# A change to a kernel

A Trainium2 kernel in raw Bass. Each change is traced through the code before it is run; then its result is given, and at the end why.

## The inputs

From the reference program:

~~~python
D_MODEL = 2048
BATCH = 1
SEQ = 256
DEPTH = 1
EPS = 1e-6
Q_BLOCK = 128
NEG = -1e30
MLA_HEADS = 8
MLA_Q_RANK = 512
MLA_KV_RANK = 256
MLA_NOPE = 128
MLA_ROPE = 64
MLA_V = 128
ROPE_THETA = 10000.0
NSA_HEADS = 16
NSA_KV_GROUPS = 2
NSA_HPG = NSA_HEADS // NSA_KV_GROUPS
NSA_DK = 64
NSA_DV = 64
CMP_LEN = 32
CMP_STRIDE = 16
CMP_HIDDEN = 256
SEL_LEN = 64
SEL_TOPK = 16
WINDOW = 512
FORCE_BONUS = 1e4
NSA_KV_WIDTH = NSA_KV_GROUPS * (NSA_DK + NSA_DV)
MIX_WIDTH = MLA_HEADS * MLA_V + NSA_HEADS * NSA_DV
MLP_HIDDEN = 4 * D_MODEL
IN_SIZES = (MLA_Q_RANK, MLA_KV_RANK, MLA_ROPE, NSA_HEADS * NSA_DK,
            NSA_KV_WIDTH, NSA_KV_WIDTH, NSA_KV_WIDTH, 3 * NSA_HEADS)
IN_WIDTH = sum(IN_SIZES)
kernel_name = "hybrid_mla_nsa_block"
_drawn_inputs = setup_inputs
def setup_inputs(seed: int = 0) -> dict:
    key = jax.random.key(seed)
    ks = jax.random.split(key, 24)
    f32 = jnp.float32
    def w(k, shape, fan_in):
        return jax.random.normal(k, shape, f32) * (fan_in ** -0.5)
    def gain(k, shape):
        return 1.0 + 0.02 * jax.random.normal(k, shape, f32)
    L = DEPTH
    return {
        "x": jax.random.normal(ks[0], (BATCH, SEQ, D_MODEL), f32),
        "positions": jnp.broadcast_to(jnp.arange(SEQ, dtype=jnp.int32), (BATCH, SEQ)),
        "attn_norm_w": gain(ks[1], (L, D_MODEL)),
        "w_in": w(ks[2], (L, D_MODEL, IN_WIDTH), D_MODEL),
        "mla_q_norm_w": gain(ks[3], (L, MLA_Q_RANK)),
        "mla_w_uq": w(ks[4], (L, MLA_Q_RANK, MLA_HEADS * (MLA_NOPE + MLA_ROPE)), MLA_Q_RANK),
        "mla_kv_norm_w": gain(ks[5], (L, MLA_KV_RANK)),
        "mla_w_ukv": w(ks[6], (L, MLA_KV_RANK, MLA_HEADS * (MLA_NOPE + MLA_V)), MLA_KV_RANK),
        "cmp_pos_k": 0.1 * jax.random.normal(ks[7], (L, CMP_LEN, NSA_DK), f32),
        "cmp_pos_v": 0.1 * jax.random.normal(ks[8], (L, CMP_LEN, NSA_DV), f32),
        "cmp_w1_k": w(ks[9], (L, CMP_LEN * NSA_DK, CMP_HIDDEN), CMP_LEN * NSA_DK),
        "cmp_w2_k": w(ks[10], (L, CMP_HIDDEN, NSA_DK), CMP_HIDDEN),
        "cmp_w1_v": w(ks[11], (L, CMP_LEN * NSA_DV, CMP_HIDDEN), CMP_LEN * NSA_DV),
        "cmp_w2_v": w(ks[12], (L, CMP_HIDDEN, NSA_DV), CMP_HIDDEN),
        "mla_out_norm_w": gain(ks[13], (L, MLA_HEADS * MLA_V)),
        "nsa_out_norm_w": gain(ks[14], (L, NSA_HEADS * NSA_DV)),
        "w_o": w(ks[15], (L, MIX_WIDTH, D_MODEL), MIX_WIDTH),
        "mlp_norm_w": gain(ks[16], (L, D_MODEL)),
        "w_up": w(ks[17], (L, D_MODEL, MLP_HIDDEN), D_MODEL),
        "w_down": w(ks[18], (L, MLP_HIDDEN, D_MODEL), MLP_HIDDEN),
        "final_norm_w": gain(ks[19], (D_MODEL,)),
    }
def setup_inputs(seed=0):
    import zlib
    import numpy as np
    out = dict(_drawn_inputs(seed))
    spreads = {}
    factors = {'mla_q_norm_w': 5.986,
     'mla_kv_norm_w': 3.747,
     'cmp_pos_k': 8.0,
     'mla_out_norm_w': 5.162,
     'nsa_out_norm_w': 5.519,
     'mlp_norm_w': 3.818,
     'final_norm_w': 2.929}
    for name, (base, spread) in spreads.items():
        noise = np.random.default_rng([zlib.crc32(name.encode()), seed]).standard_normal(out[name].shape)
        drawn = base * np.exp(spread * noise) if base else spread * noise
        out[name] = __import__('jax').numpy.asarray(drawn.astype(out[name].dtype))
    for name, factor in factors.items():
        out[name] = (out[name] * factor).astype(out[name].dtype)
    return out
~~~

## The kernel

This version passes the check below. Parts that the changes do not touch are left out, as marked.

~~~python
from contextlib import ExitStack
import numpy as np
import concourse.bass as bass
from concourse import mybir
F32 = mybir.dt.float32
F32R = mybir.dt.float32r
I32 = mybir.dt.int32
ALU = mybir.AluOpType
ACT = mybir.ActivationFunctionType
AX = mybir.AxisListType
P = 128
T, D = 256, 2048
TT = T // P
KT = D // P
EPS = 1e-6
QR, KVR, NOPE, ROPE, MH, MV = 512, 256, 128, 64, 8, 128
NH, NG, DK = 16, 2, 64
CMP_LEN, CMP_STRIDE, CMP_HID = 32, 16, 256
NC = (T - CMP_LEN) // CMP_STRIDE + 1
# ... lines 20 to 41 left out
CMP = (21, 23, 25, 27)
A_IN = (22, 24, 26, 28, 29, 30, 31, 32)
RAW, SPLIT = 4, 2
G = 8
# ... lines 46 to 109 left out
def build(nc, a, out):
    with ExitStack() as ctx:
        def seq(base, *specs):
            made = []
            for name, shape, dt in specs:
                made.append(nc.alloc_sbuf_tensor_at(name, shape, dt, offset=base))
                base += (4 * int(np.prod(shape[1:])) + 31) // 32 * 32
            return (*made, base)
# ... lines 118 to 120 left out
        w_hi, w_lo, raw, F_AT = seq(W_AT, ("w_hi", [P, SPLIT, 2048], F32R), ("w_lo", [P, SPLIT, 2048], F32R),
# ... lines 122 to 141 left out
        s_sum = s_both[:, :, :, 1, :]
# ... lines 143 to 156 left out
        ident, wcols, ones, r1, r1q, rc, rm, rn, ssq, root_w, A_AT = seq(
# ... lines 158 to 177 left out
        k2l, qpe, C_END = seq(L_AT, ("k2l", [P, 4, T], F32R), ("qpe", [P, TT, MH * ROPE], F32))
# ... lines 179 to 181 left out
        qpr, v_sb, Q_AT = seq(C_END, ("qpr", [P, TT, MH * ROPE], F32), ("v_sb", [P, TT, MH * MV], F32))
        assert Q2_END <= C_END + 4 * TT * MH * ROPE
        qh, knT, kpT, kpe, R_AT = seq(
            Q_AT, ("qh", [P, MH, T], F32R), ("knT", [P, MH, T], F32), ("kpT", [P, T], F32R), ("kpe", [P, TT, 2 * ROPE], F32))
        knL, e = seq(Q_AT + 4 * MH * T, ("knL", [P, MH, T], F32R))
# ... lines 187 to 192 left out
        assert e == R_AT
        di, prm0, _ = seq(L_AT, ("di", [P, SEEN], I32), ("prm0", [KT, P], F32))
# ... lines 195 to 208 stand in the diff
        flat = ps[:, :, :].rearrange("p b n -> p (b n)")
        def bank(b, n=512, p0=0, p1=P):
            return ps[p0:p1, b, 0:n]
        def pairs(ap):
            return ap.rearrange("p (k t) -> p k t", k=2)
        def sems(*names):
            return [ctx.enter_context(nc.semaphore(n)) for n in names]
        x_in = sems("x_in0", "x_in1", "x_in2", "x_in3")
        x_first, = sems("x_first")
        raw_in = sems(*[f"raw_in{n}" for n in range(RAW)])
        prm0_in, prm_in, cst_in, w2_in, h_in, fw_in, stored = sems("prm0_in", "prm_in", "cst_in", "w2_in", "h_in", "fw_in", "stored")
        hi_done, half_hi, lo_done, w_used, w_half = sems("hi_done", "half_hi", "lo_done", "w_used", "w_half")
        first_done, head_in, head_hi, head_lo = sems("first_done", "head_in", "head_hi", "head_lo")
        next_in, = sems("next_in")
        act_free, dve_free = sems("act_free", "dve_free")
        pool_c, dve_c = sems("pool_c", "dve_c")
        consts, warm, tables, prm_t, wcols_ok = sems("consts", "warm", "tables", "prm_t", "wcols_ok")
        xt_t, xt_hi, xt_lo, ct_t, ct_hi, ct_lo = sems("xt_t", "xt_hi", "xt_lo", "ct_t", "ct_hi", "ct_lo")
        ssq_ok, rs_ok, ang_ok, sin_ok = sems("ssq_ok", "rs_ok", "ang_ok", "sin_ok")
        c_norm, kpe_ok, qpe_out, qpr_ok, qn_out, kn_out, v_out = sems(
            "c_norm", "kpe_ok", "qpe_out", "qpr_ok", "qn_out", "kn_out", "v_out")
        kv_t, kv_out, qp_t, qp_out, blk_f, blk_hi, blk_ok = sems(
            "kv_t", "kv_out", "qp_t", "qp_out", "blk_f", "blk_hi", "blk_ok")
        v_zero, v_pad, half_ok = sems("v_zero", "v_pad", "half_ok")
        vc_hi, vc_ok = sems("vc_hi", "vc_ok")
        half_lo, = sems("half_lo")
        g_low, g_sum, v_rest = sems("g_low", "g_sum", "v_rest")
        qn_lo, kh_ok, kn_lo, kp_lo, qs_hi, qs_lo = sems("qn_lo", "kh_ok", "kn_lo", "kp_lo", "qs_hi", "qs_lo")
        kd_ok, gexp, gate_ok, q_in, q_hi, q_lo, k_hi, rbc_ok, rr_t, rr_ok = sems(
            "kd_ok", "gexp", "gate_ok", "q_in", "q_hi", "q_lo", "k_hi", "rbc_ok", "rr_t", "rr_ok")
        g_sq, g_in, g_th, g_ok, g_t, g_turned, k_t, k_ok = sems(
            "g_sq", "g_in", "g_th", "g_ok", "g_t", "g_turned", "k_t", "k_ok")
        cs_t, cs_in, cs_sub, cs_exp, pc_ok, cb_ok = sems("cs_t", "cs_in", "cs_sub", "cs_exp", "pc_ok", "cb_ok")
        bias_ok, score_t, score_m, exp_ok, prob_ok, pt_t, pt_out, o_t = sems(
# ... lines 243 to 256 stand in the diff
        win = a["w_in"][0].rearrange("(k p) n -> p k n", p=P)
        uq = a["mla_w_uq"][0].rearrange("(k p) (h e) -> p k h e", p=P, e=NOPE + ROPE)
# ... lines 259 to 262 left out
        dn = a["w_down"][0].rearrange("(g k p) n -> p g k n", p=P, g=G)
# ... lines 264 to 290 left out
        def columns(c, half):
            n = int(np.prod(chunk(c)[1]))
            return (0, n) if half is None else (half * n // 2, (half + 1) * n // 2)
        LOOP0 = MLP0 + 8
        assert raw_slot(LOOP0) == 0 and split_slot(LOOP0) == 0
        def loads(c):
            return sum(len(chunk(k)[0]) for k in range(c % RAW, c + 1, RAW))
        def up_at(g, i):
            return 2 * (8 * g - 8 + i)
# ... lines 300 to 306 stand in the diff
            return 2 * (2 + 8 * (g - 1) + 2 * p + 2 if g else 1 + p // 2)
        def spent(n):
            return LOOP0 + n + 1
        x_rows = a["x"][0].rearrange("(t p) d -> t p d", p=P)
        o_rows = out[0].rearrange("(t p) d -> t p d", p=P)
# ... lines 312 to 318 left out
        def _(sp):
            sp.dma_start(prm0[:, :], a["attn_norm_w"][0].rearrange("(r p) -> r p", p=P)).then_inc(prm0_in, 16)
            def load_x(q):
                for t in range(TT):
                    part = slice(512 * q if q else 256, 512 * q + 512)
                    sp.dma_start(x_sb[:, t, part], x_rows[t][:, part]).then_inc(x_in[q], 16)
            for c in range(LOOP0):
# ... lines 326 to 328 left out
                dst = raw[:, raw_slot(c), 0:b * w].rearrange("p (b w) -> p b w", b=b)
# ... lines 330 to 334 left out
                else:
                    for k, piece in enumerate(src):
                        sp.dma_start(dst[:, k, :].rearrange("p (h e) -> p h e", h=piece.shape[1]), piece)\
                            .then_inc(raw_in[raw_slot(c)], 16)
                if c <= 3:
                    load_x(c)
                if c == RAW - 1:
                    for src, row, n in TABLE:
                        sp.dma_start(prm[row - KT:row - KT + n, :], src).then_inc(prm_in, 16)
                    sp.dma_start(posi[:, :], a["positions"].rearrange("b (t p) -> p (b t)", p=P),
                                  allow_slow_non_contiguous=True).then_inc(cst_in, 16)
                    sp.dma_start(invf[:, :], a["inv_freq"].rearrange("(o d) -> o d", o=1).broadcast_to((P, HALF))).then_inc(cst_in, 16)
                    for twice in range(2):
                        sp.dma_start(w2k[:, :, twice, :], a["cmp_w2_k"][0].rearrange("(k p) n -> p k n", p=P)).then_inc(w2_in, 16)
                    sp.dma_start(w2v[:, :, :], a["cmp_w2_v"][0].rearrange("(k p) n -> p k n", p=P)).then_inc(w2_in, 16)
                if c == WO_M + 4:
                    sp.wait_ge(y_lo, MH)
                    for t in range(TT):
                        sp.dma_start(h_sb[:, t, :], x_rows[t]).then_inc(h_in, 16)
            def place_free(n):
                if n < RAW:
# ... lines 356 to 361 stand in the diff
                sp.dma_start(dst, dn[:, g, k:k + 2, 1024 * half:1024 * half + 1024]).then_inc(raw_in[n % RAW], 16)
            for g in range(1, G):
                for i in range(8):
# ... lines 365 to 386 stand in the diff
                sp.dma_start(o_rows[1][:, part], h_sb[:, 1, part]).then_inc(stored, 16)
            sp.wait_ge(stored, 16 * 6)
        @block.gpsimd
        def _(pool):
            chain = [0]
            def link(ins):
                chain[0] += 1
                ins.then_inc(pool_c, 1)
                pool.wait_ge(pool_c, chain[0])
            link(pool.memset(ident[:, :], 0.0))
            link(pool.affine_select(out=ident[:, :], in_=ident[:, :], compare_op=ALU.not_equal, fill=1.0, base=0,
# ... lines 398 to 443 left out
            for i, off in enumerate((0, 128, 64, 192, 256, 384, 512, 640)):
                src = kv_sb[:, :, off:off + DK].unsqueeze(2).broadcast_to((P, TT, 2, DK))
# ... lines 446 to 467 left out
            for i in range(len(STEPS) + LAG + 1):
# ... lines 469 to 476 left out
                if i == NMLA:
                    pool.wait_ge(w_used, WO_M)
# ... lines 479 to 488 left out
                for u in range(15):
                    if LASTSTEP[u] + LAG + 1 == i:
# ... lines 491 to 496 stand in the diff
                pool.tensor_tensor(h_sb[:, t, 0:1024], h_sb[:, t, 0:1024], fw[:, 0:1024], ALU.mult).then_inc(weighted, 1)
        def queries(part):
            high = (q2a, q2b)[part // 2][:, :, 2 * (part % 2):2 * (part % 2) + 2, :]
            return high, qfa[:, :, :] if part < 2 else qfb[:, part % 2, :, :]
        def sums_ready(eng, t, group, last):
            if t == 0:
                eng.wait_ge(first_done, group + 1)
            else:
                eng.wait_ge(w_used, last + 1)
        @block.scalar
        def _(act):
# ... lines 508 to 510 left out
            act.activation(sink[:, 0:1], ones[:, :], ACT.Copy).then_inc(warm, 1)
# ... lines 512 to 559 left out
            for t in range(TT):
# ... lines 561 to 563 left out
                for i, (lo, hi) in enumerate(((0, QR), (QR, QR + KVR))):
                    act.wait_ge(ssq_ok, n)
                    n += 1
                    act.activation(sink[:, lo:hi], c_sb[:, t, lo:hi], ACT.Square,
                                   accum_out=ssq[:, 2 + 2 * i + t:3 + 2 * i + t]).then_inc(ssq_ok, 1)
# ... lines 569 to 589 left out
            for i, b0 in ((0, 2), (1, 4)):
# ... lines 591 to 594 left out
                if i:
                    for j in range(2):
                        act.wait_ge(kv_t, 1 + j)
                        src = pairs(bank(6 + j))
# ... lines 599 to 616 left out
            def slot(i):
# ... lines 618 to 634 left out
                for n in range(SOFT[i - 1], SOFT[i - 1] + both) if both else ():
# ... lines 636 to 638 left out
                    act.activation(p[:, P:SEEN], p[:, P:SEEN], ACT.Exp, scale=-1.0, bias=nmax[:, n, 1:2],
                                   accum_out=den[:, n, 1:2]).then_inc(exp_ok, 1)
# ... lines 641 to 645 left out
            for kind, i in PLAN:
# ... lines 647 to 685 left out
                elif kind == "c":
                    act.wait_ge(q_in, i + 1)
                    high, full = queries(i)
                    for e in range(2):
                        r = slice(64 * e, 64 * e + 64)
                        act.activation(high[r, e, :, :], full[r, :, :], ACT.Copy).then_inc(q_hi, 1)
            def turned_hi(k):
                act.wait_ge(ht_t, k + 1)
                act.activation(xT[:, 0, k, :], bank(4 + k % 4, T), ACT.Copy,
# ... lines 695 to 699 left out
            def weights_hi(n, g, i, c0, done):
                act.wait_ge(raw_in[n % RAW], landed(n))
                if n < RAW:
                    act.wait_ge(w_used, LOOP0 - 1 + n % 2)
                act.activation(high4[:, n % RAW, c0:2048], raw[:, n % RAW, c0:2048], ACT.Copy).then_inc(done, 1)
# ... lines 705 to 717 stand in the diff
                act.wait_ge(ready, count)
                act.activation(hid[:, blocks, :], hid[:, blocks, :], ACT.Relu).then_inc(hid_ok, 1)
                act.wait_ge(hid_ok, 2 * n - 1)
                act.activation(hid[:, blocks, :], hid[:, blocks, :], ACT.Square).then_inc(hid_ok, 1)
            def first_copy(half):
                act.wait_ge(w_used, MLP0 + 4 + 4 * half)
                b = 4 * half
                act.activation(hid[:, b:b + 4, :], ps[:, b:b + 4, 0:T], ACT.Copy).then_inc(up_half, 1)
            def up_copy(g, i):
                act.wait_ge(w_used, spent(up_at(g, i)))
# ... lines 728 to 733 stand in the diff
                act.activation(hidT[:, 2 * p:2 * p + 2, :, 0, :].rearrange("p k t n -> p (k t) n"),
                               hid[:, 2 * p:2 * p + 2, :].rearrange("p k (t n) -> p (k t) n", t=TT), ACT.Copy).then_inc(hd_hi, 1)
            def tile_sums_hi(g, p):
                act.wait_ge(s_ok, 3 * (4 * g + p + 1))
                act.activation(s_part[:, p, :, 0, :], s_sum[:, p, :, :], ACT.Copy).then_inc(s_hi, 1)
            for c in range(MLP0 + 1, LOOP0):
# ... lines 740 to 743 left out
                if c in (MLP0 + 3, MLP0 + 4):
                    t = c - MLP0 - 3
                    act.wait_ge(ssq_ok, 6 + t)
                    act.activation(sink2[:, :], h_sb[:, t, :], ACT.Square, accum_out=ssq[:, 10 + t:11 + t]).then_inc(ssq_ok, 1)
                if c == MLP0 + 5:
                    first_copy(0)
                if c == MLP0 + 6:
                    square_relu(slice(0, 4), 1, first_sum, 1)
# ... lines 752 to 756 left out
            sums_hi(1, 0)
            down_weights_hi(1, 0)
            first_copy(1)
            up_weights_hi(1, 1)
            square_relu(slice(4, 8), 2, first_sum, 2)
# ... lines 762 to 767 stand in the diff
                        up_weights_hi(g, i + 1)
                    elif g < G - 1:
# ... lines 770 to 785 left out
                    elif g < G - 1:
                        down_weights_hi(g + 1, 0)
# ... lines 788 to 801 stand in the diff
                down_weights_hi(G, j)
            for t in range(TT):
                act.wait_ge(added, t + 1)
                square_sum(t, 0, 1024, 12 + 2 * t, t)
            def square_root(t, last, before):
                act.wait_ge(fsq, before)
                act.wait_ge(rest_ok, t + 1)
                act.activation(rm[:, t:t + 1], ssq[:, last:last + 1], ACT.Sqrt, scale=1.0 / D, bias=ssq[:, 12 + 2 * t:13 + 2 * t])\
                    .then_inc(sqrt_ok, 1)
            act.wait_ge(last_in, 1)
            square_sum(0, 1024, D, 13, 2)
            square_root(0, 13, 3)
            act.wait_ge(root0, 1)
            act.wait_ge(weighted, 1)
            act.activation(h_sb[:, 0, 0:1024], h_sb[:, 0, 0:1024], ACT.Copy, scale=rc[:, 0:1]).then_inc(normed0, 1)
# ... lines 817 to 831 left out
        def _(dve):
            chain = [0]
            def link(ins):
                chain[0] += 1
                ins.then_inc(dve_c, 1)
                dve.wait_ge(dve_c, chain[0])
# ... lines 838 to 938 left out
            for y in range(2):
                for g in range(NG):
                    for half in range(2):
                        src = kcT[:, 2 * y + g, 16 * half:16 * half + 16 * NC].rearrange("p (n k two) -> p k n two", n=NC, two=2)[:, :, :, 0]
# ... lines 943 to 1027 left out
            def mean_square(part, dst):
                dve.wait_ge(ysum_t, part + 1)
                square = ssq[:, 6 + 2 * part:8 + 2 * part]
                sums = ps[:, 7, 256:258] if part else ps[:, 5, 0:TT]
# ... lines 1032 to 1142 left out
            def up_weights_lo(g, i):
                n = up_at(g, i)
                dve.wait_ge(up_hi, 8 * (g - 1) + i + 1)
# ... lines 1146 to 1170 stand in the diff
                dve.wait_ge(hid_ok, hidden_blocks(g, p))
            def hidden_lo(g, p):
                dve.wait_ge(hd_hi, 4 * g + p + 1)
                high, rest = [hidT[:, 2 * p:2 * p + 2, :, part, :].rearrange("p k t n -> p (k t) n") for part in range(2)]
                low(rest, hid[:, 2 * p:2 * p + 2, :].rearrange("p k (t n) -> p (k t) n", t=TT), high).then_inc(hd_lo, 1)
            def hidden_parts(g, p):
                q = 3 * (4 * g + p)
                hidden_ready(g, p)
# ... lines 1179 to 1194 stand in the diff
            def first_add(half):
                dve.wait_ge(up_half, half + 1)
                b, o = 4 * half, hid[:, 4 * half:4 * half + 4, :]
                dve.tensor_tensor(o, ps[:, b:b + 4, T:2 * T], o, ALU.add).then_inc(first_sum, 1)
# ... lines 1199 to 1219 stand in the diff
                    for k in range(4 * (c - MLP0) + 4, 4 * (c - MLP0) + 8):
                        turned_lo(k)
# ... lines 1222 to 1227 left out
            link(dve.tensor_scalar(r1q[:, :], ssq[:, 10:12], 1.0 / D, EPS, ALU.mult, ALU.add))
            link(dve.reciprocal(r1[:, :], r1q[:, :]))
            weight_sums(1, 0)
# ... lines 1231 to 1233 left out
            weight_sums_lo(1, 0)
            first_add(1)
            down_weights_lo(1, 0)
# ... lines 1237 to 1244 stand in the diff
                        up_weights_lo(g, i + 1)
                    elif g < G - 1:
                        up_weights_lo(g + 1, 0)
                    else:
# ... lines 1249 to 1270 stand in the diff
                        down_weights_lo(G, 1)
                    if i >= 5 and g < G - 1:
                        tile_sums_lo(g, i - 5)
            def last_down():
                for t in range(TT):
                    sums_ready(dve, t, 7, LOOP0 + down_at(G, 3))
# ... lines 1277 to 1303 stand in the diff
            def last_add(t, c0, c1):
                o = h_sb[:, t, c0:c1]
                b0 = 2048 + 1024 * t - 1024
                dve.scalar_tensor_tensor(out=o, in0=flat[:, b0 + c0:b0 + c1], scalar=r1[:, t:t + 1], in1=o,
                                         op0=ALU.mult, op1=ALU.add).then_inc(last_in, 1)
            def root(t, part, rest, before, done):
                y, w, minus, half = rc[:, t:t + 1], rc[:, 2 + t:3 + t], root_w[:, t:t + 1], root_w[:, 2 + t:3 + t]
                link(dve.tensor_scalar(half, rest, -0.5, None, ALU.mult))
                dve.wait_ge(fsq, before)
                link(dve.scalar_tensor_tensor(out=minus, in0=part, scalar=-0.5 / D, in1=half, op0=ALU.mult, op1=ALU.add))
# ... lines 1314 to 1316 left out
                dve.scalar_tensor_tensor(out=y, in0=w, scalar=1.5, in1=y, op0=ALU.add, op1=ALU.mult).then_inc(done, 1)
            def last_norm(t, c0, c1):
                o = h_sb[:, t, c0:c1]
                dve.scalar_tensor_tensor(out=o, in0=o, scalar=rc[:, t:t + 1], in1=fw[:, c0:c1],
                                         op0=ALU.mult, op1=ALU.mult).then_inc(normed1, 1)
            dve.wait_ge(first_done, 9)
# ... lines 1323 to 1329 stand in the diff
            root(0, ssq[:, 13:14], ssq[:, 12:13], 3, root0)
            dve.wait_ge(last_t, 1)
# ... lines 1332 to 1338 stand in the diff
            dve.wait_ge(last_t, 3)
            dve.wait_ge(last_in, 3)
            o = h_sb[:, 1, 1792:D]
            dve.scalar_tensor_tensor(out=o, in0=bank(0, 256), scalar=r1[:, 1:2], in1=o, op0=ALU.mult, op1=ALU.add).then_inc(last_in, 1)
            dve.wait_ge(fsq, 4)
            link(dve.scalar_tensor_tensor(out=ssq[:, 14:15], in0=ssq[:, 15:16], scalar=1.0 / D, in1=ssq[:, 14:15],
                                          op0=ALU.mult, op1=ALU.add))
            dve.wait_ge(fsq, 5)
            dve.scalar_tensor_tensor(out=ssq[:, 14:15], in0=ssq[:, 10:11], scalar=1.0 / D, in1=ssq[:, 14:15],
# ... lines 1348 to 1354 left out
        def _(pe):
            def products(slot, shape, stationary, base, start, stop, free=None, only=None, freed=False, by_tile=False, second=None):
                blocks, width = shape
                cols = [(n, min(width, n + 512)) for n in range(0, width, 512)]
                for outer in range(TT if by_tile else blocks):
                    for inner in range(blocks if by_tile else TT):
# ... lines 1361 to 1367 left out
                        first, last = start and b == 0, stop and b == blocks - 1
# ... lines 1369 to 1578 left out
            def slot(i):
# ... lines 1580 to 1596 left out
                if 0 <= j < len(STEPS):
# ... lines 1598 to 1608 left out
                    else:
                        o = bank(7, T)
                        if kind == "mla":
                            first, last = True, True
                            v = [v_sb[:, t, MV * h:MV * h + MV] for t in range(TT)]
                        else:
# ... lines 1615 to 1618 left out
                            first, last = branch == 0 and e == 0, False
# ... lines 1620 to 1623 left out
            def q_products(c, only):
                part, half, s = A_IN.index(c) // 2, A_IN.index(c) % 2, split_slot(c)
# ... lines 1626 to 1643 left out
            for kind, i in PLAN:
# ... lines 1645 to 1652 left out
                elif kind == "w":
                    if i == CMP[0]:
                        pe.wait_ge(blk_ok, 1)
                    y, half, s = CMP.index(i) // 2, CMP.index(i) % 2, split_slot(i)
# ... lines 1657 to 1765 left out
            def up_block(g, i):
                n, q = up_at(g, i), 8 * (g - 1) + i
                s = n % RAW
# ... lines 1769 to 1775 left out
                              start=k == 0, stop=False)
                pe.wait_ge(up_lo, q + 1)
# ... lines 1778 to 1785 stand in the diff
                def tile_sum(part, j):
                    return s_part[:, p, j - 1, part, :]
                def block(part, at):
                    return (high4, low4)[part][:, w, 512 * at:512 * at + 512]
# ... lines 1790 to 1831 stand in the diff
                                c0 = base + 1024 * t + 512 * c
                                v = slice(1024 * b + 512 * c, 1024 * b + 512 * c + 512)
                                pe.matmul(flat[:, c0:c0 + 512], of_hidden(part, 2 * p + b, t), high4[:, w, v],
                                          start=start and b == 0 and part == 0, stop=False)
                    pe.wait_ge(dn_lo, 8 * (g - 1) + i + 1)
                    for b in range(2):
                        for c in range(2):
                            c0 = base + 1024 * t + 512 * c
# ... lines 1840 to 1861 stand in the diff
                    k = 2 * (j - 4) + b
                    o = bank(0, width) if apart else flat[:, HIGH[t] + n0:HIGH[t] + n0 + width]
                    w = slice(1024 * b + n0, 1024 * b + n0 + width)
# ... lines 1865 to 1868 left out
            for j in (6, 7):
                pe.wait_ge(dn_lo, 8 * (G - 1) + j + 1)
                for n0 in (0, 512):
                    m = last_block(0, j, n0)
            m.then_inc(first_done, 1)
            pe.wait_ge(added, 2)
# ... lines 1875 to 1895 left out
~~~

## The check

Each version is built for the chip and then run in the instruction-level simulator with its race detector on. The run must end, and the outputs must be finite and agree with the reference within bounds. A version can fail by a data race, a semaphore race, a deadlock, NaN or inf, wrong values, a read of memory that it has not written, or a refusal by the build. The simulator fills memory that was never written with NaN and refuses most reads of bytes that still belong to an earlier tile.

## Change 1, to the kernel above

~~~diff
--- before.py
+++ after.py
@@ -195,14 +195,18 @@
         x_sb, _ = seq(C_END, ("x_sb", [P, TT, D], F32))
         h_sb, e = seq(Q_AT, ("h_sb", [P, TT, D], F32))
         assert e <= R_AT
-        sink2, e = seq(C_END, ("sink2", [P, D], F32))
+        sink2, e = seq(A_AT + 3 * P + 4 * 3 * 2048, ("sink2", [P, D], F32))
         assert e <= Q_AT
-        hid, acc, T_AT = seq(A_AT, ("hid", [P, 8, T], F32), ("acc", [P, TT, 1024], F32))
+        T_AT = A_AT + 3 * P
         t_low, t_high, e = seq(T_AT, ("t_low", [P, 2, 2048], F32R), ("t_high", [P, 2, 2048], F32R))
+        t_sum, e = seq(T_AT, ("t_sum", [P, 2, 2048], F32))
+        sink3, e = seq(T_AT, ("sink3", [P, 1024], F32))
+        whole, e = seq(T_AT, ("whole", [P, 2, 7, 512], F32))
+        hid, acc, e = seq(T_AT + 4 * 4 * 2048, ("hid", [P, 8, T], F32), ("acc", [P, 1024], F32))
         assert e <= Q_AT
-        t_sum, e = seq(T_AT, ("t_sum", [P, 2, 2048], F32))
-        acc7, e = seq(Q_AT + 4 * TT * D, ("acc7", [P, 7, 512], F32))
+        stage, e = seq(Q_AT + 4 * TT * D, ("stage", [P, 7, 512], F32))
         assert e <= nc.sbuf_usable_end
+        sums = nc.dram_tensor("product_sums", (P, 2, 7, 512), F32, kind="Internal").ap()
         fw, e = seq(X_AT, ("fw", [P, D], F32))
         assert e <= Y_AT
         ps = ctx.enter_context(nc.psum_tensor("ps", [P, 8, 512], F32))
@@ -243,14 +247,14 @@
             "bias_ok", "score_t", "score_m", "exp_ok", "prob_ok", "pt_t", "pt_out", "o_t")
         y_out, y_sq, y_hi, y_lo, sq_sum, ysum_t, ysum_ok, yr_ok, guessed = sems(
             "y_out", "y_sq", "y_hi", "y_lo", "sq_sum", "ysum_t", "ysum_ok", "yr_ok", "guessed")
-        merged, added, weighted, normed0, normed1, fsq, root_ok = sems(
-            "merged", "added", "weighted", "normed0", "normed1", "fsq", "root_ok")
+        merged, added, weighted, normed0, normed1, fsq = sems(
+            "merged", "added", "weighted", "normed0", "normed1", "fsq")
         ht_t, ht_hi, ht_lo, hd_hi, hd_lo = sems("ht_t", "ht_hi", "ht_lo", "hd_hi", "hd_lo")
         up_hi, up_lo, dn_hi, dn_lo, sum_ok, sum_hi, sum_lo = sems(
             "up_hi", "up_lo", "dn_hi", "dn_lo", "sum_ok", "sum_hi", "sum_lo")
         first_sum, up_half, up_sum, hid_ok, s_ok, s_hi, s_lo = sems(
             "first_sum", "up_half", "up_sum", "hid_ok", "s_ok", "s_hi", "s_lo")
-        prod_out, half_t, half_out = sems("prod_out", "half_t", "half_out")
+        prod_out, stage_in, back = sems("prod_out", "stage_in", "back")
         last_t, last_in, weighted0, root0, root1 = sems("last_t", "last_in", "weighted0", "root0", "root1")
         sin_table, = sems("sin_table")
         rest_ok, sqrt_ok, sqrt_table, root_n = sems("rest_ok", "sqrt_ok", "sqrt_table", "root_n")
@@ -300,7 +304,7 @@
         def down_at(g, i):
             return up_at(g, i) + 1 if g < G else up_at(G, 0) + i
         def quad(n):
-            return n % 2 == 1 and n < up_at(G, 0) and n // 2 % 8 < 4
+            return n % 2 == 1 and n < up_at(G, 0)
         def landed(n):
             return 16 * (loads(LOOP0 - RAW + n % RAW) + sum(2 if quad(m) else 1 for m in range(n % RAW, n + 1, RAW)))
         def hidden_blocks(g, p):
@@ -356,6 +360,13 @@
                     sp.wait_ge(lo_done, LOOP0 + n - RAW + 1)
                 else:
                     sp.wait_ge(w_used, spent(n - RAW))
+            def load_quad(g, i):
+                n, half, k = down_at(g, i), i // 4, 2 * (i % 4)
+                place_free(n)
+                dst = raw[:, n % RAW, :].rearrange("p (b n) -> p b n", b=4)
+                for c, into in enumerate((dst[:, 1:3, :], dst[:, 0:4:3, :])):
+                    c0 = 1024 * half + 512 * c
+                    sp.dma_start(into, dn[:, g - 1, k:k + 2, c0:c0 + 512]).then_inc(raw_in[n % RAW], 16)
             def load_down(n, g, k, half):
                 place_free(n)
                 dst = raw[:, n % RAW, :].rearrange("p (a n) -> p a n", a=2)
@@ -365,22 +376,22 @@
                     n = up_at(g, i)
                     place_free(n)
                     sp.dma_start(raw[:, n % RAW, :].rearrange("p (k n) -> p k n", k=KT), upb[:, :, g, i, :]).then_inc(raw_in[n % RAW], 16)
-                    n = down_at(g, i)
-                    if i < 4:
-                        place_free(n)
-                        dst = raw[:, n % RAW, :].rearrange("p (b n) -> p b n", b=4)
-                        for half, into in enumerate((dst[:, 1:3, :], dst[:, 0:4:3, :])):
-                            sp.dma_start(into, dn[:, g - 1, 2 * i:2 * i + 2, 512 * half:512 * half + 512]).then_inc(raw_in[n % RAW], 16)
-                    else:
-                        load_down(n, g - 1, 2 * (i - 4), 1)
+                    load_quad(g, i)
             for j in range(8):
+                if j == 4:
+                    for half in range(2):
+                        sp.wait_ge(stage_in, 32 * (2 * G - 3 + half))
+                        if half:
+                            sp.wait_ge(back, 16)
+                        sp.wait_ge(w_used, spent(down_at(G - 1, 7)))
+                        sp.dma_start(whole[:, half, :, :], sums[:, half, :, :]).then_inc(back, 16)
                 load_down(down_at(G, j), G - 1, 2 * (j % 4), j // 4)
             sp.wait_ge(w_used, spent(up_at(G - 1, 7)))
             sp.dma_start(fw[:, :], a["final_norm_w"].rearrange("(o d) -> o d", o=1).broadcast_to((P, D))).then_inc(fw_in, 16)
             sp.wait_ge(normed0, 1)
             sp.dma_start(o_rows[0][:, 0:1024], h_sb[:, 0, 0:1024]).then_inc(stored, 16)
             sp.wait_ge(normed1, 1)
-            sp.dma_start(o_rows[0][:, 1024:D], acc[:, 0, :]).then_inc(stored, 16)
+            sp.dma_start(o_rows[0][:, 1024:D], acc[:, :]).then_inc(stored, 16)
             for q, (done, count) in enumerate(((normed1, 2), (normed0, 2), (normed1, 3))):
                 sp.wait_ge(done, count)
                 part = (slice(1024, 1280), slice(0, 512), slice(1280, D))[q]
@@ -491,6 +502,20 @@
                         sum_squares(u)
                 if i == LASTSTEP[MH] + LAG + 2:
                     root_of_sums(0, rm[:, :])
+            def add_products(g, half):
+                pool.wait_ge(prod_out, 7 * (2 * (g - 1) + half + 1))
+                for banks in (slice(0, 4), slice(4, 7)):
+                    if g == 1:
+                        pool.dma_start(sums[:, half, banks, :], stage[:, banks, :]).then_inc(stage_in, 16)
+                    else:
+                        pool.dma_start(sums[:, half, banks, :], stage[:, banks, :], accum_op=ALU.add).then_inc(stage_in, 16)
+            for g in range(1, G):
+                for i in range(8):
+                    if i == 0 and g > 1:
+                        add_products(g - 1, 1)
+                    if i == 4:
+                        add_products(g, 0)
+            add_products(G - 1, 1)
             pool.wait_ge(fw_in, 16)
             for t in range(TT):
                 pool.wait_ge(fsq, t + 1)
@@ -705,13 +730,13 @@
             def up_weights_hi(g, i):
                 weights_hi(up_at(g, i), g, i, 0, up_hi)
             def down_weights_hi(g, i):
-                weights_hi(down_at(g, i), g, i, 512 if g < G and i < 4 else 0, dn_hi)
-            def sums_hi(g, p):
-                s = 4 * (g - 1) + p
+                weights_hi(down_at(g, i), g, i, 512 if g < G else 0, dn_hi)
+            def sums_hi(g, i):
+                s = 8 * (g - 1) + i
                 for half in range(2):
                     act.wait_ge(sum_ok, 3 * s + (3 if half else 1))
                     if half == 0 and s >= 2:
-                        act.wait_ge(w_used, spent(down_at((s - 2) // 4 + 1, (s - 2) % 4)))
+                        act.wait_ge(w_used, spent(2 * s - 3))
                     c = slice(1024 * half, 1024 * half + 1024)
                     act.activation(t_high[:, s % 2, c], t_sum[:, s % 2, c], ACT.Copy).then_inc(sum_hi, 1)
             def square_relu(blocks, n, ready, count):
@@ -728,6 +753,13 @@
                 act.wait_ge(hd_lo, 4 * (g - 1) + i // 2 + 1)
                 act.wait_ge(s_ok, 3 * (4 * (g - 1) + i // 2 + 1))
                 act.activation(hid[:, i, :], bank(0, T), ACT.Copy).then_inc(up_half, 1)
+            def products_out(g, half):
+                m = 2 * (g - 1) + half
+                act.wait_ge(w_used, spent(down_at(g, 4 * half + 3)))
+                if m:
+                    act.wait_ge(stage_in, 32 * m)
+                for b in range(1, 8):
+                    act.activation(stage[:, b - 1, :], bank(b), ACT.Copy).then_inc(prod_out, 1)
             def hidden_hi(g, p):
                 act.wait_ge(hid_ok, hidden_blocks(g, p))
                 act.wait_ge(w_used, spent(down_at(g, 4 + p)) if g else MLP0)
@@ -762,6 +794,10 @@
             hidden_hi(0, 2)
             for g in range(1, G):
                 for i in range(8):
+                    if i == 0 and g > 1:
+                        products_out(g - 1, 1)
+                    if i == 4:
+                        products_out(g, 0)
                     if (g, i) == (1, 0):
                         up_copy(1, 0)
                     elif i < 7:
@@ -788,14 +824,15 @@
                     else:
                         down_weights_hi(G, 1)
                     square_relu(slice(i, i + 1), 3 + 8 * (g - 1) + i, up_sum, 8 * (g - 1) + i + 1)
-                    if i < 3:
+                    if i < 7:
                         sums_hi(g, i + 1)
-                    elif i == 7 and g < G - 1:
+                    elif g < G - 1:
                         sums_hi(g + 1, 0)
             def square_sum(t, c0, c1, into, n):
                 if n:
                     act.wait_ge(fsq, n)
-                act.activation(sink2[:, 0:c1 - c0], h_sb[:, t, c0:c1], ACT.Square, accum_out=ssq[:, into:into + 1]).then_inc(fsq, 1)
+                act.activation(sink3[:, 0:c1 - c0], h_sb[:, t, c0:c1], ACT.Square, accum_out=ssq[:, into:into + 1]).then_inc(fsq, 1)
+            products_out(G - 1, 1)
             down_weights_hi(G, 2)
             hidden_hi(G - 1, 3)
             for j in range(3, 8):
@@ -1146,25 +1183,25 @@
                 low(low4[:, n % RAW, :], raw[:, n % RAW, :], high4[:, n % RAW, :]).then_inc(up_lo, 1)
             def down_weights_lo(g, i):
                 n = down_at(g, i)
-                c0 = 512 if g < G and i < 4 else 0
+                c0 = 512 if g < G else 0
                 if c0:
-                    dve.wait_ge(sum_ok, 3 * (4 * (g - 1) + i + 1))
+                    dve.wait_ge(sum_ok, 3 * (8 * (g - 1) + i + 1))
                 dve.wait_ge(dn_hi, 8 * (g - 1) + i + 1)
                 low(low4[:, n % RAW, c0:2048], raw[:, n % RAW, c0:2048], high4[:, n % RAW, c0:2048]).then_inc(dn_lo, 1)
-            def weight_sums(g, p):
-                n, s = down_at(g, p), 4 * (g - 1) + p
+            def weight_sums(g, i):
+                n, s = down_at(g, i), 8 * (g - 1) + i
                 dve.wait_ge(raw_in[n % RAW], landed(n))
                 if s >= 2:
-                    dve.wait_ge(w_used, spent(down_at((s - 2) // 4 + 1, (s - 2) % 4)))
+                    dve.wait_ge(w_used, spent(2 * s - 3))
                 r = raw[:, n % RAW, :].rearrange("p (b n) -> p b n", b=4)
                 o = t_sum[:, s % 2, :].rearrange("p (b n) -> p b n", b=4)
-                dve.tensor_tensor(o[:, 0:2, :], r[:, 0:1, :].broadcast_to((P, 2, 512)), r[:, 1:4:2, :], ALU.subtract).then_inc(sum_ok, 1)
+                dve.tensor_tensor(o[:, 0:2, :], r[:, 0:1, :].broadcast_to((P, 2, 512)), r[:, 1:4:2, :], ALU.add).then_inc(sum_ok, 1)
                 dve.wait_ge(sum_ok, 3 * s + 1)
-                dve.tensor_tensor(o[:, 2, :], r[:, 3, :], o[:, 0, :], ALU.subtract).then_inc(sum_ok, 1)
+                dve.tensor_tensor(o[:, 2, :], o[:, 0, :], r[:, 3, :], ALU.add).then_inc(sum_ok, 1)
                 dve.wait_ge(sum_ok, 3 * s + 2)
-                dve.tensor_tensor(o[:, 3, :], o[:, 2, :], r[:, 2, :], ALU.subtract).then_inc(sum_ok, 1)
-            def weight_sums_lo(g, p):
-                s = 4 * (g - 1) + p
+                dve.tensor_tensor(o[:, 3, :], o[:, 2, :], r[:, 2, :], ALU.add).then_inc(sum_ok, 1)
+            def weight_sums_lo(g, i):
+                s = 8 * (g - 1) + i
                 dve.wait_ge(sum_hi, 2 * s + 2)
                 low(t_low[:, s % 2, :], t_sum[:, s % 2, :], t_high[:, s % 2, :]).then_inc(sum_lo, 1)
             def hidden_ready(g, p):
@@ -1179,16 +1216,16 @@
                 if g < G - 1:
                     dve.wait_ge(w_used, spent(down_at(g, 4 + p)) if g else MLP0)
                     a11, a12 = [hid[:, 2 * p + j, 0:P] for j in range(2)]
-                    a21, a22 = [hid[:, 2 * p + j, P:T] for j in range(2)]
-                    s1, s2, s3, s4 = [s_sum[:, p, j, :] for j in range(4)]
-                    dve.tensor_tensor(s3, a21, a11, ALU.subtract).then_inc(s_ok, 1)
-                    dve.tensor_tensor(s1, a21, a22, ALU.add)
+                    near = hid[:, 2 * p:2 * p + 2, :].rearrange("p k (t n) -> p (k t) n", t=TT)[:, 0:4:3, :]
+                    s3, s1, s2, s4 = [s_sum[:, p, j, :] for j in range(4)]
+                    dve.tensor_tensor(s_sum[:, p, 0:2, :], hid[:, 2 * p:2 * p + 1, P:T].broadcast_to((P, 2, P)), near, ALU.subtract)\
+                        .then_inc(s_ok, 1)
                     dve.wait_ge(s_ok, q + 1)
-                    dve.tensor_tensor(s2, s3, a22, ALU.add).then_inc(s_ok, 1)
+                    dve.tensor_tensor(s2, s1, a11, ALU.subtract).then_inc(s_ok, 1)
                 hidden_lo(g, p)
                 if g < G - 1:
                     dve.wait_ge(s_ok, q + 2)
-                    dve.tensor_tensor(s4, a12, s2, ALU.subtract).then_inc(s_ok, 1)
+                    dve.tensor_tensor(s4, a12, s2, ALU.add).then_inc(s_ok, 1)
             def tile_sums_lo(g, p):
                 dve.wait_ge(s_hi, 4 * g + p + 1)
                 low(s_part[:, p, :, 1, :], s_sum[:, p, :, :], s_part[:, p, :, 0, :]).then_inc(s_lo, 1)
@@ -1199,21 +1236,6 @@
             def up_add(g, i):
                 dve.wait_ge(up_half, 2 + 8 * (g - 1) + i + 1)
                 dve.tensor_tensor(hid[:, i, :], ps[:, 0, T:2 * T], hid[:, i, :], ALU.add).then_inc(up_sum, 1)
-            def products_out(g, banks):
-                dve.wait_ge(w_used, spent(down_at(g, 3)))
-                for b in banks:
-                    o = acc7[:, b - 1, :]
-                    m = dve.tensor_copy(o, bank(b)) if g == 1 else dve.tensor_tensor(o, bank(b), o, ALU.add)
-                    m.then_inc(prod_out, 1)
-            def half_add(g):
-                for t in range(TT):
-                    if t == 0:
-                        dve.wait_ge(half_t, g)
-                    else:
-                        dve.wait_ge(w_used, spent(down_at(g, 7)))
-                    o, src = acc[:, t, :], flat[:, 2048 + 1024 * t:3072 + 1024 * t]
-                    m = dve.tensor_copy(o, src) if g == 1 else dve.tensor_tensor(o, src, o, ALU.add)
-                    m.then_inc(half_out, 1)
             for c in range(MLP0 + 1, LOOP0):
                 split_lo(c)
                 if c <= MLP0 + 2:
@@ -1237,8 +1259,6 @@
             hidden_parts(0, 2)
             for g in range(1, G):
                 for i in range(8):
-                    if i == 4:
-                        products_out(g, (4, 5, 6, 7))
                     if i == 1:
                         hidden_parts(g - 1, 3)
                     if i < 7:
@@ -1249,22 +1269,17 @@
                         down_weights_lo(G, 0)
                     if i == 1:
                         tile_sums_lo(g - 1, 3)
-                    if i == 4:
-                        products_out(g, (1, 2, 3))
                     if i >= 5:
                         hidden_parts(g, i - 5)
                     up_add(g, i)
                     if i == 0 and g == 1:
                         tile_sums_lo(0, 2)
-                    if i < 3:
+                    if i < 7:
                         weight_sums(g, i + 1)
                         down_weights_lo(g, i + 1)
                         weight_sums_lo(g, i + 1)
-                    elif i < 7:
-                        down_weights_lo(g, i + 1)
                     elif g < G - 1:
                         weight_sums(g + 1, 0)
-                        half_add(g)
                         down_weights_lo(g + 1, 0)
                         weight_sums_lo(g + 1, 0)
                     else:
@@ -1277,27 +1292,27 @@
                     o = h_sb[:, t, 0:1024]
                     dve.scalar_tensor_tensor(out=o, in0=flat[:, 1024 * t:1024 * t + 1024], scalar=r1[:, t:t + 1], in1=o,
                                              op0=ALU.mult, op1=ALU.add).then_inc(added, 1)
-            def combine(dst, x, y, op):
-                link(dve.tensor_tensor(acc7[:, dst, :], acc7[:, x, :], acc7[:, y, :], op))
-            def merge(t, c0, c1, src):
-                o = h_sb[:, t, c0:c1]
-                dve.scalar_tensor_tensor(out=o, in0=src, scalar=r1[:, t:t + 1], in1=o, op0=ALU.mult, op1=ALU.add).then_inc(merged, 1)
-            half_add(G - 1)
+            def combine(half, dst, x, y, op):
+                w = whole[:, half, :, :]
+                link(dve.tensor_tensor(w[:, dst, :], w[:, x, :], w[:, y, :], op))
+            def merge(half):
+                dve.wait_ge(back, 16 * (half + 1))
+                for dst, x, y, op in ((1, 0, 1, ALU.add), (0, 0, 5, ALU.add), (6, 6, 0, ALU.subtract), (0, 4, 0, ALU.subtract),
+                                      (2, 0, 2, ALU.add), (3, 3, 6, ALU.subtract), (6, 6, 4, ALU.add)):
+                    combine(half, dst, x, y, op)
+                for n, q in enumerate((1, 2, 3, 6)):
+                    t, c0 = n // 2, 1024 * half + 512 * (n % 2)
+                    o = h_sb[:, t, c0:c0 + 512]
+                    dve.scalar_tensor_tensor(out=o, in0=whole[:, half, q, :], scalar=r1[:, t:t + 1], in1=o, op0=ALU.mult, op1=ALU.add)\
+                        .then_inc(merged, 1)
             hidden_parts(G - 1, 3)
-            down_weights_lo(G, 2)
-            for n, (dst, x, y, op) in enumerate(((1, 0, 1, ALU.add), (0, 0, 5, ALU.add), (6, 0, 6, ALU.add), (0, 0, 4, ALU.add),
-                                                 (2, 0, 2, ALU.add), (3, 6, 3, ALU.subtract), (6, 6, 4, ALU.add))):
-                combine(dst, x, y, op)
-                if n == 3:
-                    down_weights_lo(G, 3)
-            for n, q in enumerate((1, 2, 3, 6)):
-                merge(n // 2, 512 * (n % 2), 512 * (n % 2) + 512, acc7[:, q, :])
-            dve.wait_ge(half_out, 2 * (G - 1))
-            for t in range(TT):
-                merge(t, 1024, D, acc[:, t, :])
-            for j in range(4, 6):
+            for j in range(2, 4):
                 down_weights_lo(G, j)
-            dve.wait_ge(merged, 6)
+            merge(0)
+            down_weights_lo(G, 4)
+            merge(1)
+            down_weights_lo(G, 5)
+            dve.wait_ge(merged, 8)
             last_down()
             for j in range(6, 8):
                 down_weights_lo(G, j)
@@ -1323,7 +1338,7 @@
             last_add(0, 1024, D)
             dve.wait_ge(fw_in, 16)
             dve.wait_ge(last_in, 1)
-            dve.tensor_tensor(acc[:, 0, :], h_sb[:, 0, 1024:D], fw[:, 1024:D], ALU.mult).then_inc(weighted0, 1)
+            dve.tensor_tensor(acc[:, :], h_sb[:, 0, 1024:D], fw[:, 1024:D], ALU.mult).then_inc(weighted0, 1)
             dve.wait_ge(fsq, 2)
             dve.tensor_scalar(ssq[:, 12:13], ssq[:, 12:13], 1.0 / D, EPS, ALU.mult, ALU.add).then_inc(rest_ok, 1)
             dve.wait_ge(rest_ok, 1)
@@ -1332,7 +1347,7 @@
             last_add(1, 1024, 1536)
             dve.wait_ge(root0, 1)
             dve.wait_ge(weighted0, 1)
-            dve.tensor_scalar(acc[:, 0, :], acc[:, 0, :], rc[:, 0:1], None, ALU.mult).then_inc(normed1, 1)
+            dve.tensor_scalar(acc[:, :], acc[:, :], rc[:, 0:1], None, ALU.mult).then_inc(normed1, 1)
             link(dve.tensor_scalar(ssq[:, 14:15], ssq[:, 14:15], 1.0 / D, EPS, ALU.mult, ALU.add))
             dve.wait_ge(last_t, 2)
             last_add(1, 1536, D)
@@ -1778,8 +1793,9 @@
                 for k in range(KT):
                     m = pe.matmul(bank(0, T), low4[:, s, P * k:P * k + P], xT[:, 0, k, :], start=False, stop=k == KT - 1)
                 m.then_inc(w_used, 1)
-            def down_quad(g, p):
-                n, s = down_at(g, p), 4 * (g - 1) + p
+            def down_quad(g, i):
+                n, s, p = down_at(g, i), 8 * (g - 1) + i, i % 4
+                m = 2 * (g - 1) + i // 4
                 w = n % RAW
                 def tile(part, j, t):
                     return hidT[:, 2 * p + j, t, part, :]
@@ -1790,42 +1806,40 @@
                 def block_sum(part, at):
                     return (t_high, t_low)[part][:, s % 2, 512 * at:512 * at + 512]
                 left = {1: lambda part: tile(part, 0, 0), 2: lambda part: tile(part, 1, 0), 3: lambda part: tile_sum(part, 4),
-                        4: lambda part: tile(part, 1, 1), 5: lambda part: tile_sum(part, 1), 6: lambda part: tile_sum(part, 2),
-                        7: lambda part: tile_sum(part, 3)}
+                        4: lambda part: tile(part, 1, 1), 5: lambda part: tile_sum(part, 2), 6: lambda part: tile_sum(part, 3),
+                        7: lambda part: tile_sum(part, 1)}
                 right = {1: lambda part: block(part, 1), 2: lambda part: block(part, 2), 3: lambda part: block(part, 3),
                          4: lambda part: block_sum(part, 3), 5: lambda part: block_sum(part, 0),
                          6: lambda part: block_sum(part, 2), 7: lambda part: block_sum(part, 1)}
                 pe.wait_ge(hd_lo, 4 * (g - 1) + p + 1)
                 pe.wait_ge(s_lo, 4 * (g - 1) + p + 1)
-                pe.wait_ge(dn_hi, 8 * (g - 1) + p + 1)
+                pe.wait_ge(dn_hi, s + 1)
                 for b in (1, 2, 3, 5, 7, 6, 4):
-                    if b == 1 and p == 0 and g > 1:
-                        pe.wait_ge(prod_out, 7 * (g - 1))
+                    if b == 1 and p == 0 and m:
+                        pe.wait_ge(prod_out, 7 * m)
                     if b == 5:
                         pe.wait_ge(sum_hi, 2 * s + 2)
-                        if p == 0 and g == 1:
+                        if s == 0:
                             pe.wait_ge(first_sum, 2)
-                        elif p == 0:
-                            pe.wait_ge(half_out, 2 * (g - 1))
                     pe.matmul(bank(b), left[b](0), right[b](0), start=p == 0, stop=False)
                     pe.matmul(bank(b), left[b](1), right[b](0), start=False, stop=False)
                 for b in (1, 2, 3, 5, 7, 6, 4):
                     if b == 1:
-                        pe.wait_ge(dn_lo, 8 * (g - 1) + p + 1)
+                        pe.wait_ge(dn_lo, s + 1)
                     if b == 5:
                         pe.wait_ge(sum_lo, s + 1)
-                    m = pe.matmul(bank(b), left[b](0), right[b](1), start=False, stop=p == 3)
-                m.then_inc(w_used, 1)
-            def down_half(g, i, base, start, stop, done):
-                n, p = down_at(g, i), i % 4
+                    last = pe.matmul(bank(b), left[b](0), right[b](1), start=False, stop=p == 3)
+                last.then_inc(w_used, 1)
+            def down_half(i, base, start, stop):
+                g, n, p = G, down_at(G, i), i % 4
                 w = n % RAW
                 pe.wait_ge(hd_lo, 4 * (g - 1) + p + 1)
                 pe.wait_ge(dn_hi, 8 * (g - 1) + i + 1)
                 for t in range(TT):
-                    if start and g < G:
-                        pe.wait_ge(prod_out, 7 * (g - 1) + 2 + 2 * t)
-                    if start and g == G and i == 4:
-                        pe.wait_ge(half_out, 2 * (G - 2) + t + 1)
+                    if start and i == 0:
+                        pe.wait_ge(prod_out, 7 * (2 * G - 3) + 1 + 2 * t)
+                    if start and i == 4:
+                        pe.wait_ge(prod_out, 7 * (2 * G - 2))
                     for part in range(2):
                         for b in range(2):
                             for c in range(2):
@@ -1840,22 +1854,18 @@
                             v = slice(1024 * b + 512 * c, 1024 * b + 512 * c + 512)
                             m = pe.matmul(flat[:, c0:c0 + 512], of_hidden(0, 2 * p + b, t), low4[:, w, v], start=False, stop=stop and b == 1)
                     if stop and t == 0:
-                        m.then_inc(done, 1)
+                        m.then_inc(first_done, 1)
                 m.then_inc(w_used, 1)
             for g in range(1, G):
                 for i in range(8):
                     up_block(g, i)
-                    if i < 4:
-                        down_quad(g, i)
-                    else:
-                        down_half(g, i, 2048, i == 4, i == 7, half_t)
+                    down_quad(g, i)
             for j in range(4):
                 if j == 0:
                     pe.wait_ge(up_sum, 8 * (G - 1))
-                    pe.wait_ge(prod_out, 7 * (G - 1))
-                down_half(G, j, 0, j == 0, j == 3, first_done)
+                down_half(j, 0, j == 0, j == 3)
             for j in range(4, 6):
-                down_half(G, j, 2048, j == 4, False, first_done)
+                down_half(j, 2048, j == 4, False)
             def last_block(t, j, n0, width=512, apart=False):
                 s = down_at(G, j) % RAW
                 for b in range(2):
~~~

### Trace

1. The hunks in order.
- Layout: `sink2` moves to A_AT+384+24576. `T_AT` becomes A_AT+384, with `t_sum`, `sink3` and `whole` over it, and `hid`, `acc` at T_AT+32768. `acc7` becomes `stage`, and a DRAM tensor `sums` is added.
- Semaphores: `root_ok`, `half_t`, `half_out` go; `stage_in`, `back` come.
- `quad(n)`: every odd n below `up_at(G, 0)`.
- SP: `load_quad` for all i, and `whole` loads at j == 4.
- Pool: `add_products`, 14 rounds of two DMAs.
- ACT: `products_out`, `sums_hi` with s up to 55, `sink3`.
- DVE: plus signs in the weight sums, new tile sums, `merge(half)`, removal of `half_add`.
- PE: `down_quad` for all 8 i, new left operands, `down_half` for g = G only.

2. Space. `t_low`, `t_high` take 32768 bytes from T_AT; `hid` adds 8192 and `acc` 4096, ending at A_AT+45440. The old chain ended at A_AT+49152 under `assert e <= Q_AT`, so this fits. `sink2` ends at A_AT+33152, and `stage` has the bytes of `acc7`.

3. Loads. `up_at(8, 0)` is 112 and `down_at(7, 7)` is 111. Odd n from 1 to 111 issue two DMAs each and `landed` adds 2 for exactly those; n from 112 on add 1. The counts agree.

4. Block contents. For c = 0 the columns go to blocks 1 and 2 (B11, B21); for c = 1 to blocks 0 and 3 (B12, B22). The sums are o0 = B11+B12, o1 = B12+B22, o2 = o0+B22, o3 = o2+B21.

5. Tile sums. `near` takes (k t) indices 0 and 3, which are a11 and a22, shape (P, 2, P), as the broadcast. Slots: s3 = a21-a11, s1 = a21-a22, s2 = s1-a11, s4 = a12+s2. `s_ok` rises three times per (g, p), as the waits q+1, q+2 and 3*(...) expect.

6. Do the signs still give the product? The products are M1 = a11·B11, M2 = a12·B21, M3 = s4·B22, M4 = a22·o3, M5 = s1·o0, M6 = s2·o2, M7 = s3·o1. `tile_sum(part, 2)` is slot 1, namely s1, so the left table matches. With U = M1+M6, the `combine` list gives w1 = M1+M2, w2 = M5-U+M3, w3 = M4-M7+U, w6 = M7-U+M5. Expanding w2: the a11·B11, a11·B12 and cross terms cancel to a11·B12+a12·B22. Check on B11: M5 gives a21-a22; -M1 gives -a11; -M6 gives -(a21-a22-a11); the total is zero. On B22: s4-s2 = a12. On B12: (a21-a22)-s2 = a11. For w3, B11: a22+a11+s2 = a21; B12: a22-s3+s2 = 0; B21: a22; B22: a22-s3+s2 = 0. For w6, B11: s1-a11-s2 = 0; B12: s3-s2+s1 = a21; B22: s3-s2 = a22. All four quadrants are right, and q = 1, 2, 3, 6 land at t = 0, 0, 1, 1 in columns 1024·half and +512.

7. Slots of the sums. Slot s%2 was last read by quad s-2, n = 2(s-2)+1 = 2s-3, which is what `spent(2 * s - 3)` names. s = 2 waits for n = 1; s = 55 waits for n = 107. `t_sum` shares bytes with `t_low`; `low` runs in place after `sum_hi` 2s+2, so ACT has read it.

8. `hidT` and `s_part` are read now by quads p and 4+p. `hidden_hi` and `hidden_parts` wait for `spent(down_at(g, 4 + p))`, the later reader; `tile_sums_hi` follows through `s_ok`. Closed.

9. Can `stage` be overwritten under a DMA? Round m = 2(g-1)+half: ACT waits `stage_in` 32·m, the full total of all earlier DMAs, so partial counts cannot meet it. Pool waits `prod_out` 7(m+1). Accumulates to one half are two rounds apart, and round m+1 starts after 32(m+1), so each read-modify-write has landed before the next. This meets the Trainium skill's DMA warning to wait for an earlier DMA's semaphore around accumulating DMAs. Its DMA page also requires GpSimd for accumulation, which is where these are issued. The g = 1 rounds write all seven banks plainly first, so `sums` is defined. The slices hold 2048 and 1536 elements per partition, within the count of 2048 that the page gives for the adder.

10. PSUM. ACT reads banks 1–7 after `spent(down_at(g, 4*half+3))`; PE restarts at p == 0 after `prod_out` 7m. Meanwhile `up_block` writes bank 0 only. For s = 0 banks 4–7 wait for `first_sum` 2. In `down_half`, m = 13: t = 0 waits 92 (bank 1 copied), t = 1 waits 94 (banks 2, 3), i = 4 waits 98 (banks 4–7). Bank 0 is covered by `up_sum` 56. Each bank starts its own accumulation group.

11. Does ACT's new wait close a cycle? At i = 4 it needs quad (g, 3). Its splits and sums were issued at trip 2 on ACT and DVE, and the p = 3 tiles came at trip 1. At i = 0, g > 1, it needs quad (g-1, 7), prepared at trip 6. `hidden_parts(g, i-5)` needs quad (g, i-1); quad (g, 4) waits for `prod_out` 7(2g-1), which ACT issues at the head of trip 4. SP's stop at j == 4 needs round 13, which needs only n ≤ 113, since ACT issues it behind `down_weights_hi(G, 1)`. Loads for n = 114, 115 precede it. No cycle.

12. `whole` covers 28672 bytes of `t_low`/`t_high`. SP waits `spent(down_at(G - 1, 7))`, after the last PE read, whose `sum_hi`/`sum_lo` waits cover the writers. Half 0 waits 416, half 1 waits 448, its last two DMAs. DVE waits `back` 16 and 32, and SP waits 16 before the second load, so the counts are unambiguous.

13. `sink3` overlies `whole`. Its first write waits for `added`, which follows `merged` 8, so the merge reads are done. Its slices in the printed calls are 1024 wide.

14. `sink2` is new over A_AT+24960. The printed ACT writers come at c = MLP0+3 and MLP0+4, after the attention weights. The last readers of those bytes stand in lines left out. Its later overlap, slot 1 of `t_high`, is written by ACT only after `sum_ok`, which follows the DVE statistics of `ssq[:, 10:12]`. Likewise, whether `root_ok` is used elsewhere is not printed.

15. Precision: the sums still go through the high/low split and fp32, and the chosen signs subtract the nonnegative squared tiles from one another, so growth is modest.

16. The riskiest new access is the accumulating DMA on `sums` and the reuse of `stage`; `act.wait_ge(stage_in, 32 * m)` closes it. The relocated `sink2` remains the residual uncertainty. The forecast is that the version passes.

Verdict before the run: it passes the check (chance of passing: 80 in 100).

### Result

The version passed the check. It also gave the right result on a Trainium2 chip.

## Why change 1 passed

A near version deadlocked:

~~~text
DeadlockException: Deadlock detected!
simulate(): machine quiescent with 38 timeline(s) still parked — deadlock:
  core 0 I-1792: parked on SemWait { wait: SyncWait { sync_type: semaphore, id: 230, ant_name: Some("sum_ok"), wait_mode: sem_ge_imm, wait_value: Some(4), wait_reg: None }, receive_overhead_ns: 8 }
  core 0 I-319: parked on SemWait { wait: SyncWait { sync_type: semaphore, id: 119, ant_name: Some("w_used"), wait_mode: sem_ge_imm, wait_value: Some(61), wait_reg: None }, receive_overhead_ns: 0 }
[cut]
~~~

From that version to this one:

~~~diff
--- before.py
+++ after.py
@@ -1276,10 +1276,10 @@
                         tile_sums_lo(0, 2)
                     if i < 7:
+                        weight_sums(g, i + 1)
                         down_weights_lo(g, i + 1)
-                        weight_sums(g, i + 1)
                         weight_sums_lo(g, i + 1)
                     elif g < G - 1:
+                        weight_sums(g + 1, 0)
                         down_weights_lo(g + 1, 0)
-                        weight_sums(g + 1, 0)
                         weight_sums_lo(g + 1, 0)
                     else:
~~~

The place that could most easily have broken is the DVE's own order around `sum_ok`. `down_weights_lo` opens, for every g < G, with `dve.wait_ge(sum_ok, 3 * (8 * (g - 1) + i + 1))`. Only `weight_sums`, on the same engine, raises that semaphore, three times per call. The loop issues `weight_sums(g, i + 1)` first, then `down_weights_lo(g, i + 1)`, and in the `elif g < G - 1` branch `weight_sums(g + 1, 0)` before `down_weights_lo(g + 1, 0)`. Each wait is therefore met by earlier work on that queue.

The near version swapped those calls. After `weight_sums(1, 0)` the count is 3. `down_weights_lo(1, 1)` then waits for 6, and the three increments stand behind it on the same queue. The message's `sum_ok` wait of 4 is likely ACT's `sums_hi(1, 1)`, whose first wait is 3·1+1 = 4. The DVE's own wait would be for 6, and it is not in the printed part. The `w_used` 61 wait cannot be tied to a line, since `LOOP0` is not printed as a number.

The rule comes from the code: an in-order engine cannot pass a wait whose increments it issues later. The recombination signs and the `stage_in` totals also hold.

The trace in hindsight. The forecast was right. Steps 6, 9 and 10 carry the pass: the recombination gives all four quadrants, `stage` is rewritten only after the full 32·m, and 92, 94 and 98 match the banks copied out. Step 11, "No cycle.", reaches a true end but follows only ACT's and SP's new waits, `hidden_parts` and the `prod_out` wait of quad (g, 4); it does not test the DVE's `sum_ok` wait against the order of `weight_sums` and `down_weights_lo`, where the near version stopped. Step 14 rested on left-out lines for the earlier readers of the bytes of `sink2` and for `root_ok`; the pass settles both for the simulator, and the right result on the chip shows no harm in that run.

To carry over. When a change extends a wait to more loop trips, check that the calls raising that semaphore on the same in-order engine are issued before the wait in every branch, including the one that moves to the next group.
